# Reworked start-up: memory loaded per tile, first input norm moved ahead of the rotary tables, and a vector-engine reorder in the stick-breaking phase

A Trainium2 kernel in raw Bass, reviewed for correctness before it was run.

## The reference

~~~python
import jax
import jax.numpy as jnp
from jax import lax
import numpy as np
D_MODEL = 1024
BATCH = 1
SEQ = 256
DEPTH = 2
HEAD_DIM = 64
SB_HEADS = D_MODEL // 256
SB_WIDTH = SB_HEADS * HEAD_DIM
CV_WIDTH = D_MODEL // 4
CV_KERNEL = 31
DL_HEADS = D_MODEL // 128
DL_WIDTH = DL_HEADS * HEAD_DIM
MIX_WIDTH = SB_WIDTH + CV_WIDTH + DL_WIDTH
IN_WIDTH = 3 * SB_WIDTH + 2 * CV_WIDTH + 3 * DL_WIDTH
DL_PATTERN = ((128, 1), (512, 4), (2048, 16))
BLOCK = 128
ROPE_THETA = 10000.0
N_MEM = 256
X_HEADS = 4
X_HEAD_DIM = D_MODEL // X_HEADS
D_FF = 2816
FFN_KERNEL = 3
EPS = 1e-6
kernel_name = 'hybrid_stickbreak_conformer_dilated'
def rms_norm(x, g):
    xf = x.astype(jnp.float32)
    y = xf * lax.rsqrt(jnp.mean(xf * xf, axis=-1, keepdims=True) + EPS)
    return (y * g.astype(jnp.float32)).astype(x.dtype)
def layer_norm(x, g, b):
    xf = x.astype(jnp.float32)
    mu = jnp.mean(xf, axis=-1, keepdims=True)
    var = jnp.mean(jnp.square(xf - mu), axis=-1, keepdims=True)
    y = (xf - mu) * lax.rsqrt(var + EPS)
    return (y * g.astype(jnp.float32) + b.astype(jnp.float32)).astype(x.dtype)
def causal_depthwise_conv(x, w, b):
    k_width, ch = w.shape
    y = lax.conv_general_dilated(
        x, w[:, None, :].astype(x.dtype), window_strides=(1,),
        padding=((k_width - 1, 0),), dimension_numbers=('NWC', 'WIO', 'NWC'),
        feature_group_count=ch)
    return y + b.astype(x.dtype)
def rope(x, positions):
    half = x.shape[-1] // 2
    inv_freq = ROPE_THETA ** (-jnp.arange(half, dtype=jnp.float32) / half)
    ang = positions.astype(jnp.float32)[..., None] * inv_freq
    cos = jnp.cos(ang)[:, :, None, :]
    sin = jnp.sin(ang)[:, :, None, :]
    xf = x.astype(jnp.float32)
    x1, x2 = xf[..., :half], xf[..., half:]
    return jnp.concatenate([x1 * cos - x2 * sin, x2 * cos + x1 * sin], axis=-1).astype(x.dtype)
def stick_breaking_attention(q, k, v):
    b_, s_, h_, hd = q.shape
    scale = hd ** -0.5
    qh, kh, vh = (t.transpose(0, 2, 1, 3) for t in (q, k, v))
    outs = []
    for n in range(s_ // BLOCK):
        t0, t1 = n * BLOCK, (n + 1) * BLOCK
        z = jnp.einsum('bhqc,bhkc->bhqk', qh[:, :, t0:t1], kh[:, :, :t1]).astype(jnp.float32) * scale
        t_idx = t0 + jnp.arange(BLOCK)[:, None]
        s_idx = jnp.arange(t1)[None, :]
        before = s_idx < t_idx
        log_keep = jnp.where(before, jax.nn.log_sigmoid(-z), 0.0)
        between = lax.cumsum(log_keep, axis=3, reverse=True) - log_keep
        a = jnp.where(before, jnp.exp(jax.nn.log_sigmoid(z) + between), 0.0)
        outs.append(jnp.einsum('bhqk,bhkc->bhqc', a.astype(vh.dtype), vh[:, :, :t1]))
    o = jnp.concatenate(outs, axis=2)
    return o.transpose(0, 2, 1, 3)
def dilated_branch(q, k, v, window, dilation):
    b_, s_, h_, hd = q.shape
    w_steps = window // dilation
    assert w_steps <= BLOCK
    seq_sub = s_ // dilation
    nb = -(-seq_sub // BLOCK)
    pad_len = nb * BLOCK - seq_sub
    scale = hd ** -0.5
    def to_sub(t):
        t = t.reshape(b_, seq_sub, dilation, h_, hd).transpose(0, 2, 3, 1, 4)
        t = jnp.pad(t, ((0, 0), (0, 0), (0, 0), (0, pad_len), (0, 0)))
        return t.reshape(b_, dilation, h_, nb, BLOCK, hd)
    def with_prev(t):
        prev = jnp.pad(t, ((0, 0), (0, 0), (0, 0), (1, 0), (0, 0), (0, 0)))[:, :, :, :-1]
        return jnp.concatenate([prev, t], axis=4)
    qs = to_sub(q)
    kw = with_prev(to_sub(k))
    vw = with_prev(to_sub(v))
    s = jnp.einsum('brhnqc,brhnkc->brhnqk', qs, kw).astype(jnp.float32) * scale
    qi = jnp.arange(nb)[:, None, None] * BLOCK + jnp.arange(BLOCK)[None, :, None]
    ki = (jnp.arange(nb)[:, None, None] - 1) * BLOCK + jnp.arange(2 * BLOCK)[None, None, :]
    dist = qi - ki
    valid = (dist >= 0) & (dist <= w_steps) & (ki >= 0)
    s = jnp.where(valid, s, -jnp.inf)
    m = jnp.max(s, axis=-1, keepdims=True)
    p = jnp.exp(s - m)
    den = jnp.sum(p, axis=-1, keepdims=True)
    o = jnp.einsum('brhnqk,brhnkc->brhnqc', (p / den).astype(v.dtype), vw)
    lse = (m + jnp.log(den))[..., 0]
    o = o.reshape(b_, dilation, h_, nb * BLOCK, hd)[:, :, :, :seq_sub]
    o = o.transpose(0, 3, 1, 2, 4).reshape(b_, s_, h_, hd)
    lse = lse.reshape(b_, dilation, h_, nb * BLOCK)[:, :, :, :seq_sub]
    lse = lse.transpose(0, 3, 1, 2).reshape(b_, s_, h_)
    return o, lse
def dilated_mixture(q, k, v):
    outs, lses = [], []
    for window, dilation in DL_PATTERN:
        o, lse = dilated_branch(q, k, v, window, dilation)
        outs.append(o)
        lses.append(lse)
    wts = jax.nn.softmax(jnp.stack(lses, axis=-1), axis=-1)
    o = jnp.einsum('bshn,nbshc->bshc', wts, jnp.stack(outs, axis=0).astype(jnp.float32))
    return o.astype(v.dtype)
def conformer_conv(val, gate, cv_w, cv_b, cv_ln_g, cv_ln_b, cv_pw_w, cv_pw_b):
    g = val * jax.nn.sigmoid(gate)
    c = causal_depthwise_conv(g, cv_w, cv_b)
    c = jax.nn.silu(layer_norm(c, cv_ln_g, cv_ln_b))
    return c @ cv_pw_w + cv_pw_b
def hybrid_mixer(h, positions, w_in, cv_w, cv_b, cv_ln_g, cv_ln_b, cv_pw_w, cv_pw_b, w_out):
    b_, s_, _ = h.shape
    u = h @ w_in
    o1 = 3 * SB_WIDTH
    o2 = o1 + 2 * CV_WIDTH
    sb = u[..., :o1].reshape(b_, s_, 3, SB_HEADS, HEAD_DIM)
    cv = u[..., o1:o2]
    dl = u[..., o2:].reshape(b_, s_, 3, DL_HEADS, HEAD_DIM)
    a_out = stick_breaking_attention(sb[:, :, 0], sb[:, :, 1], sb[:, :, 2]).reshape(b_, s_, SB_WIDTH)
    b_out = conformer_conv(cv[..., :CV_WIDTH], cv[..., CV_WIDTH:], cv_w, cv_b, cv_ln_g, cv_ln_b, cv_pw_w, cv_pw_b)
    q = rope(dl[:, :, 0], positions)
    k = rope(dl[:, :, 1], positions)
    c_out = dilated_mixture(q, k, dl[:, :, 2]).reshape(b_, s_, DL_WIDTH)
    return jnp.concatenate([a_out, b_out, c_out], axis=-1) @ w_out
def memory_cross_attention(h, mem_n, wq, wk, wv, wo):
    b_, s_, _ = h.shape
    q = (h @ wq).reshape(b_, s_, X_HEADS, X_HEAD_DIM)
    k = (mem_n @ wk).reshape(b_, -1, X_HEADS, X_HEAD_DIM)
    v = (mem_n @ wv).reshape(b_, -1, X_HEADS, X_HEAD_DIM)
    s = jnp.einsum('bshc,bmhc->bhsm', q, k).astype(jnp.float32) * (X_HEAD_DIM ** -0.5)
    p = jax.nn.softmax(s, axis=-1).astype(v.dtype)
    o = jnp.einsum('bhsm,bmhc->bshc', p, v).reshape(b_, s_, D_MODEL)
    return o @ wo
def conv_ffn(h, w_up, conv_w, conv_b, w_down):
    u = causal_depthwise_conv(h @ w_up, conv_w, conv_b)
    gate, val = u[..., :D_FF], u[..., D_FF:]
    return (jax.nn.gelu(gate, approximate=True) * val) @ w_down
def setup_inputs(seed: int = 0) -> dict:
    key = jax.random.key(seed)
    ks = jax.random.split(key, 32)
    f32 = jnp.float32
    def dense(k, shape, fan_in):
        return jax.random.normal(k, shape, f32) * (fan_in ** -0.5)
    def gain(k, shape):
        return 1.0 + 0.02 * jax.random.normal(k, shape, f32)
    def bias(k, shape):
        return 0.02 * jax.random.normal(k, shape, f32)
    offset = jax.random.randint(ks[2], (BATCH, 1), 0, 1024, dtype=jnp.int32)
    positions = (offset + jnp.arange(SEQ, dtype=jnp.int32)[None, :]).astype(jnp.int32)
    return {
        'x': jax.random.normal(ks[0], (BATCH, SEQ, D_MODEL), f32),
        'mem': jax.random.normal(ks[1], (BATCH, N_MEM, D_MODEL), f32),
        'positions': positions,
        'mix_norm_pre': gain(ks[3], (DEPTH, D_MODEL)),
        'w_in': dense(ks[4], (DEPTH, D_MODEL, IN_WIDTH), D_MODEL),
        'cv_w': dense(ks[5], (DEPTH, CV_KERNEL, CV_WIDTH), CV_KERNEL),
        'cv_b': bias(ks[6], (DEPTH, CV_WIDTH)),
        'cv_ln_g': gain(ks[7], (DEPTH, CV_WIDTH)),
        'cv_ln_b': bias(ks[8], (DEPTH, CV_WIDTH)),
        'cv_pw_w': dense(ks[9], (DEPTH, CV_WIDTH, CV_WIDTH), CV_WIDTH),
        'cv_pw_b': bias(ks[10], (DEPTH, CV_WIDTH)),
        'w_out': dense(ks[11], (DEPTH, MIX_WIDTH, D_MODEL), MIX_WIDTH),
        'mix_norm_post': gain(ks[12], (DEPTH, D_MODEL)),
        'x_norm_pre': gain(ks[13], (DEPTH, D_MODEL)),
        'mem_norm': gain(ks[14], (DEPTH, D_MODEL)),
        'x_wq': dense(ks[15], (DEPTH, D_MODEL, D_MODEL), D_MODEL),
        'x_wk': dense(ks[16], (DEPTH, D_MODEL, D_MODEL), D_MODEL),
        'x_wv': dense(ks[17], (DEPTH, D_MODEL, D_MODEL), D_MODEL),
        'x_wo': dense(ks[18], (DEPTH, D_MODEL, D_MODEL), D_MODEL),
        'x_norm_post': gain(ks[19], (DEPTH, D_MODEL)),
        'ffn_norm_pre': gain(ks[20], (DEPTH, D_MODEL)),
        'ffn_w_up': dense(ks[21], (DEPTH, D_MODEL, 2 * D_FF), D_MODEL),
        'ffn_conv_w': dense(ks[22], (DEPTH, FFN_KERNEL, 2 * D_FF), FFN_KERNEL),
        'ffn_conv_b': bias(ks[23], (DEPTH, 2 * D_FF)),
        'ffn_w_down': dense(ks[24], (DEPTH, D_FF, D_MODEL), D_FF),
        'ffn_norm_post': gain(ks[25], (DEPTH, D_MODEL)),
    }
def reference(x, mem, positions, mix_norm_pre, w_in, cv_w, cv_b, cv_ln_g, cv_ln_b, cv_pw_w, cv_pw_b,
              w_out, mix_norm_post, x_norm_pre, mem_norm, x_wq, x_wk, x_wv, x_wo, x_norm_post,
              ffn_norm_pre, ffn_w_up, ffn_conv_w, ffn_conv_b, ffn_w_down, ffn_norm_post):
    h = x
    for l in range(DEPTH):
        y = hybrid_mixer(rms_norm(h, mix_norm_pre[l]), positions, w_in[l], cv_w[l], cv_b[l],
                         cv_ln_g[l], cv_ln_b[l], cv_pw_w[l], cv_pw_b[l], w_out[l])
        h = h + rms_norm(y, mix_norm_post[l])
        y = memory_cross_attention(rms_norm(h, x_norm_pre[l]), rms_norm(mem, mem_norm[l]),
                                   x_wq[l], x_wk[l], x_wv[l], x_wo[l])
        h = h + rms_norm(y, x_norm_post[l])
        y = conv_ffn(rms_norm(h, ffn_norm_pre[l]), ffn_w_up[l], ffn_conv_w[l], ffn_conv_b[l], ffn_w_down[l])
        h = h + rms_norm(y, ffn_norm_post[l])
    return h
_drawn_inputs = setup_inputs
def setup_inputs(seed=0):
    import zlib
    import numpy as np
    out = dict(_drawn_inputs(seed))
    spreads = {}
    factors = {'cv_ln_g': 3.689,
     'cv_ln_b': 4.655,
     'mix_norm_post': 2.884,
     'x_norm_pre': 3.329,
     'x_norm_post': 3.29,
     'ffn_norm_pre': 2.988,
     'ffn_conv_b': 2.858,
     'ffn_norm_post': 4.114,
     'cv_pw_b': 2.975}
    for name, (base, spread) in spreads.items():
        noise = np.random.default_rng([zlib.crc32(name.encode()), seed]).standard_normal(out[name].shape)
        drawn = base * np.exp(spread * noise) if base else spread * noise
        out[name] = jnp.asarray(drawn.astype(out[name].dtype))
    for name, factor in factors.items():
        out[name] = (out[name] * factor).astype(out[name].dtype)
    return out
~~~

## The kernel before

This version passed the check below.

Parts that the change does not touch are left out, as marked.

~~~python
from contextlib import ExitStack
import numpy as np
import concourse.bass as bass
from concourse import mybir
F32 = mybir.dt.float32
F32R = mybir.dt.float32r
BF16 = mybir.dt.bfloat16
I32 = mybir.dt.int32
ACT = mybir.ActivationFunctionType
ALU = mybir.AluOpType
AX_X = mybir.AxisListType.X
P = 128
DEPTH = 2
D = 1024
SEQ = 256
TOK = SEQ // P
KC = D // P
HD = 64
SB_W, CV_W, DL_W = 256, 256, 512
DL_HEADS = DL_W // HD
CV_K = 31
D_FF = 2816
FFC = D_FF // P
X_HEADS = 4
EPS = 1e-6
NT = 512
HALF = HD // 2
UNITS = 2
GW = UNITS * NT
PER_TILE = KC // UNITS
UP_TILES = 2 * D_FF // NT
DOWN_GROUPS = FFC // UNITS
G_WK0 = 0
G_IN = G_WK0 + PER_TILE
G_DLQ, G_CV, G_DLK, G_DLV, G_SBQK, G_SBV = (G_IN + i * PER_TILE for i in range(6))
G_WK1 = G_SBV + PER_TILE // 2
G_WV0 = G_WK1 + PER_TILE
G_OUT = G_WV0 + PER_TILE
G_WV1 = G_OUT + 2 * PER_TILE
G_XQ = G_WV1 + PER_TILE
G_XO = G_XQ + 2 * PER_TILE
G_UP = G_XO + 2 * PER_TILE
G_DOWN = G_UP + UP_TILES * PER_TILE
GROUPS = G_DOWN + 2 * DOWN_GROUPS
RING = 4
AHEAD = RING - 1
MIX_ORDER = (4, 5, 6, 7, 0, 2, 3, 1)
PC_CVW = 0
PC_CVB = PC_CVW + 2 * CV_K
PC_LNG = PC_CVB + 2
PC_LNB = PC_LNG + 2
PC_PWB = PC_LNB + 2
PC_FW = PC_PWB + 2
PC_FB = PC_FW + 3 * 2 * FFC
PC = PC_FB + 2 * FFC
AW = 3 * P
CC_ID = 0
CC_TRI = CC_ID + P
CC_ONE = CC_TRI + P
CC_SB = CC_ONE + P
CC_NEG = CC_SB + 2 * AW
CC_MUL = CC_NEG + AW
CC_FRQ = CC_MUL + AW
CC = CC_FRQ + HALF
MEM_G, MIX_PRE, MIX_POST, X_PRE, X_POST, FFN_PRE, FFN_POST = range(7)
class Chain:
    def __init__(self, engine, sem):
        self.engine, self.sem, self.n = engine, sem, 0
    def link(self, instruction):
        self.n += 1
        instruction.then_inc(self.sem, 1)
# ... lines 72 to 76 left out
class Signal:
    def __init__(self, sem, per_layer, before=0, unit=1):
        self.sem, self.per_layer, self.before, self.unit, self.made = sem, per_layer, before, unit, 0
    def up(self, instruction):
        self.made += 1
        return instruction.then_inc(self.sem, self.unit)
    def at(self, layer, n):
        return (layer * self.per_layer + (self.before + n)) * self.unit
def hybrid_trunk(nc, x, mem, pos, consts, gains, params, pw, stream, out):
    with ExitStack() as ctx:
        def sb(name, cols, dt=F32):
            return ctx.enter_context(nc.sbuf_tensor(name, [P, cols], dt))
        signals = {}
        def signal(name, per_layer, before=0, unit=1):
            s = Signal(ctx.enter_context(nc.semaphore(name)), per_layer, before, unit)
# ... lines 92 to 96 left out
        h = sb("h", TOK * D)
        xn = sb("xn", TOK * D)
        xT_hi = sb("xT_hi", KC * SEQ, F32R)
        xT_lo = sb("xT_lo", KC * SEQ, F32R)
# ... lines 101 to 103 left out
        mT_lo = sb("mT_lo", KC * SEQ, F32R)
        memn = sb("memn", TOK * D)
        KT = sb("KT", KC * SEQ)
        V = sb("V", TOK * D)
        gpre = sb("gpre", D)
        gpost = sb("gpost", D)
        par = sb("par", PC)
        pww = sb("pww", 2 * CV_W)
        cst = sb("cst", CC)
        trig = sb("trig", TOK * 2 * HALF)
        stat = sb("stat", 96)
        posi = sb("posi", TOK, I32)
        zero = sb("zero", 2, F32R)
        junk = sb("junk", TOK * D, BF16)
        g_bytes = FFC * SEQ * 4
        ARENA = 48 * 1024 // 4
# ... lines 120 to 145 left out
        sb_w = [a.rearrange("p c n -> p (c n)")[:, 0:2 * AW] for a in (dqT, dkT)]
        rows = xn[:, 0:TOK * NT]
        taken[0] = 0
        qT = part(KC * SEQ).rearrange("p (c n) -> p c n", c=KC)
# ... lines 150 to 153 left out
        def bank(name):
            return ctx.enter_context(nc.psum_tensor(name, [P, NT], F32))
        accs = [[bank(f"acc{s}{t}") for t in range(TOK)] for s in range(2)]
        psA = ctx.enter_context(nc.psum_tensor("psAB", [P, 2, NT], F32))
        psAB = [psA[:, 0], psA[:, 1]]
        psC = ctx.enter_context(nc.psum_tensor("psCD", [P, 2, NT], F32))
        psCD = [psC[:, 0], psC[:, 1]]
        up_banks = [[accs[0][0], accs[0][1], accs[1][0], accs[1][1]], psAB + psCD]
        def up_chunk(j, c):
            return up_banks[j % 2][c][:, 0:SEQ] if j else accs[1][c // 2][:, c % 2 * SEQ:(c % 2 + 1) * SEQ]
        attended = accs[1][1][:, 0:SEQ]
        y_banks = [[a[:, :] for a in accs[0]], [a[:, :] for a in accs[1]], psAB]
        ident = cst[:, CC_ID:CC_ID + P]
        tri = cst[:, CC_TRI:CC_TRI + P]
        ones = cst[:, CC_ONE:CC_ONE + P]
        sbmask = cst[:, CC_SB:CC_SB + 2 * AW]
        negm = cst[:, CC_NEG:CC_NEG + AW]
        mult = cst[:, CC_MUL:CC_MUL + AW]
        raw_in = [signal(f"raw_in{s}", GROUPS // RING, unit=16) for s in range(RING)]
        w_hi = signal("w_hi", GROUPS)
        w_lo = signal("w_lo", GROUPS)
        w_used = signal("w_used", GROUPS, before=RING)
        mem_in = signal("mem_in", 0, before=1, unit=16)
        cst_in = signal("cst_in", 0, before=1, unit=16)
        x_in = signal("x_in", 0, before=1, unit=16)
        pos_in = signal("pos_in", 0, before=1, unit=16)
        trig_arg = signal("trig_arg", 0, before=1)
        trig_ready = signal("trig_ready", 0, before=1)
        mgain_in = signal("mgain_in", 0, before=1, unit=16)
        gpre_in = signal("gpre_in", 4, before=1, unit=16)
        gpost_in = signal("gpost_in", 3, before=1, unit=16)
        par_in = signal("par_in", 2, before=2, unit=16)
        mem_sq = signal("mem_sq", 0, before=TOK)
        mem_ms = signal("mem_ms", 0, before=TOK)
        mem_rs = signal("mem_rs", 0, before=TOK)
        mg_done = signal("mg_done", TOK, before=TOK)
        mt_tr = signal("mt_tr", 2 * TOK, before=2 * TOK)
        mt_hi = signal("mt_hi", 2 * TOK, before=2 * TOK)
        mt_lo = signal("mt_lo", 2 * TOK, before=2 * TOK)
        h_ready = signal("h_ready", 3 * 2 * TOK, before=2 * TOK)
        h_sq = signal("h_sq", 3 * 2 * TOK)
        h_ms = signal("h_ms", 3 * TOK)
        h_rs = signal("h_rs", 3 * TOK)
        xn_ready = signal("xn_ready", 3 * 2 * TOK)
        xt_tr = signal("xt_tr", 3 * 2 * TOK)
        xt_hi = signal("xt_hi", 3 * 2 * TOK)
# ... lines 200 to 263 left out
        g_lo = signal("g_lo", UP_TILES)
        zero_set = signal("zero_set", 0, before=1)
        half_set = signal("half_set", 0, before=1)
        dve_chain = ctx.enter_context(nc.semaphore("dve_chain"))
        act_chain = ctx.enter_context(nc.semaphore("act_chain"))
        out_done = signal("out_done", 0, before=TOK, unit=16)
        def st(i, n=1):
            return stat[:, i:i + n]
        S_HSQ, S_HMS, S_HRS, S_H0, S_YSQ, S_YMS, S_YRS, S_Y0, S_POW = 0, 4, 6, 8, 10, 14, 16, 18, 20
        S_MX, S_NB, S_DEN, S_RDEN = 24, 32, 40, 48
        S_BN, S_MV, S_LMS, S_LRS = 56, 68, 72, 74
        S_XMX, S_XNB, S_XDEN, S_XRD = 76, 80, 84, 88
        def chunks(buf, b, t):
            return buf[:, :].rearrange("p (c n) -> p c n", c=KC)[:, 4 * b:4 * b + 4, t * P:(t + 1) * P]
        def blocks(ps, n=4):
            return ps[:, 0:n * P].rearrange("p (c n) -> p c n", c=n)
        block = ctx.enter_context(nc.Block())
        def wait(engine, signal_, layer, n):
            engine.wait_ge(signal_.sem, signal_.at(layer, n))
        def accumulated(engine, layer, groups):
            wait(engine, w_used, layer, groups)
        @block.sync
        def _(sp_):
            tiles = lambda a: a.rearrange("(t p) n -> p t n", p=P)
            mem_in.up(sp_.dma_start(memn[:, :].rearrange("p (t n) -> p t n", t=TOK), tiles(mem)))
            mgain_in.up(sp_.dma_start(gpre[:, :], gains[0, MEM_G, :].partition_broadcast(P)))
            cst_in.up(sp_.dma_start(cst[:, :], consts))
            for s in range(2):
                sp_.dma_start(raw[:, s * GW:(s + 1) * GW], stream[s]).then_inc(raw_in[s].sem, 16)
            x_in.up(sp_.dma_start(h[:, :].rearrange("p (t n) -> p t n", t=TOK), tiles(x)))
            for s in range(2, RING):
                sp_.dma_start(raw[:, s * GW:(s + 1) * GW], stream[s]).then_inc(raw_in[s].sem, 16)
            with sp_.Fori(1, DEPTH * GROUPS // RING) as r:
                for s in range(RING):
                    sp_.wait_ge(w_lo.sem, r * RING + (s + 1 - RING))
                    sp_.dma_start(raw[:, s * GW:(s + 1) * GW], stream[r * RING + s]).then_inc(raw_in[s].sem, 16)
            for s in range(RING):
                sp_.wait_ge(w_lo.sem, DEPTH * GROUPS + s + 1 - RING)
                sp_.dma_start(raw[:, s * GW:(s + 1) * GW], stream[s]).then_inc(raw_in[s].sem, 16)
            for t in range(TOK):
                wait(sp_, h_ready, DEPTH, 2 * (t + 1) - 2 * TOK)
                out_done.up(sp_.dma_start(out[t * P:(t + 1) * P, :], h[:, t * D:(t + 1) * D]))
            for s in range(RING):
                wait(sp_, raw_in[s], DEPTH, 1)
            wait(sp_, out_done, 0, 0)
        @block.gpsimd
        def _(pool):
# ... lines 311 to 322 left out
            for t in range(TOK):
                wait(pool, mem_ms, 0, t - TOK + 1)
                mem_rs.up(rsqrt(S_HRS + t, S_HMS + t))
            wait(pool, mg_done, 0, 0)
            gain(gpre, gpre_in, 0, MIX_PRE)
            def before_sub_layer(l, i, t):
                wait(pool, h_ms, l, TOK * i + t + 1)
                h_rs.up(rsqrt(S_HRS + t, S_HMS + t))
            for t in range(TOK):
                before_sub_layer(0, 0, t)
            with pool.Fori(0, DEPTH) as l:
                def turn(i):
                    for t in range(TOK):
                        wait(pool, y_ms, l, TOK * i + t + 1)
                        y_rs.up(rsqrt(S_YRS + t, S_YMS + t))
                        before_sub_layer(l, i + 1, t)
                wait(pool, xn_ready, l, 2 * TOK)
                gain(gpre, gpre_in, l, X_PRE)
                for t in range(TOK):
                    wait(pool, ln_ms, l, t + 1)
                    ln_rs.up(rsqrt(S_LRS + t, S_LMS + t))
                turn(0)
                wait(pool, h_ready, l, 2 * TOK)
                gain(gpost, gpost_in, l, X_POST)
                wait(pool, xn_ready, l, 4 * TOK)
                gain(gpre, gpre_in, l, FFN_PRE)
                turn(1)
                wait(pool, h_ready, l, 4 * TOK)
                gain(gpost, gpost_in, l, FFN_POST)
                wait(pool, xn_ready, l, 6 * TOK)
                gain(gpre, gpre_in, l + 1, MEM_G)
                wait(pool, mg_done, l, TOK)
                gain(gpre, gpre_in, l + 1, MIX_PRE)
                turn(2)
                wait(pool, h_ready, l, 6 * TOK)
                gain(gpost, gpost_in, l + 1, MIX_POST)
                load_params(l + 1)
            wait(pool, gpre_in, DEPTH, 0)
            wait(pool, gpost_in, DEPTH, 0)
            wait(pool, par_in, DEPTH, 0)
        @block.scalar
        def _(act):
            own = Chain(act, act_chain)
            def memory_hi(l, t, n0=0):
                for b in range(2):
                    wait(act, mt_tr, l, n0 + 2 * t + b + 1)
                    mt_hi.up(act.activation(chunks(mT_hi, b, t), blocks(psCD[b]), ACT.Copy))
            def split_group(l, g):
                s = g % RING
                wait(act, raw_in[s], l, g // RING + 1)
                wait(act, w_used, l, g + 1 - RING)
                w_hi.up(act.activation(whi[:, s * GW:(s + 1) * GW], raw[:, s * GW:(s + 1) * GW], ACT.Copy))
            def squares_h(l, i, t):
                for n in range(2):
                    cols = slice(t * D + n * NT, t * D + (n + 1) * NT)
                    wait(act, h_ready, l, 2 * TOK * (i - 1) + 2 * t + n + 1)
                    h_sq.up(act.activation(junk[:, cols], h[:, cols], ACT.Square, accum_out=st(S_HSQ + 2 * t + n)))
            act.wait_ge(mem_in.sem, 16)
            for t in range(TOK):
                mem_sq.up(act.activation(junk[:, t * D:(t + 1) * D], memn[:, t * D:(t + 1) * D], ACT.Square,
                                         accum_out=st(S_HSQ + t)))
            split_group(0, 0)
            for t in range(TOK):
                memory_hi(0, t, -2 * TOK)
            for g in range(1, RING):
                split_group(0, g)
            act.wait_ge(trig_arg.sem, 1)
            trig_ready.up(act.activation(trig[:, :], trig[:, :], ACT.Sin))
            act.wait_ge(x_in.sem, 16)
            for t in range(TOK):
                squares_h(0, 0, t)
            with act.Fori(0, DEPTH) as l:
                split_to = [RING]
                def split(upto):
                    for g in range(split_to[0], upto + 1):
                        split_group(l, g)
                    split_to[0] = max(split_to[0], upto + 1)
                def square_y(t, n, bank_set):
                    y_sq.up(act.activation(junk[:, t * D + n * NT:t * D + (n + 1) * NT], y_banks[bank_set][t],
                                           ACT.Square, accum_out=st(S_YSQ + 2 * t + n)))
                def squares_first(bank_set, g_end):
                    accumulated(act, l, g_end)
                    for t in range(TOK):
                        square_y(t, 0, bank_set)
                def turn(i, halves, g_end):
                    for n, bank_set, ready, _ in halves:
                        wait(act, y_tile0, l, ready)
                        square_y(0, n, bank_set)
                    split(g_end + 1)
                    squares_h(l, i + 1, 0)
                    for n, bank_set, _, g in halves:
                        accumulated(act, l, g)
# ... lines 415 to 418 left out
                    else:
                        split(g_end + 3)
                        if i == 0:
                            input_hi(i + 1, 0)
                    squares_h(l, i + 1, 1)
                def input_hi(i, t):
                    for b in range(2):
# ... lines 426 to 450 left out
                def p_columns(c):
                    for r in range(2):
# ... lines 453 to 455 left out
                        pT_in.up(act.activation(pT[:, r, :], psCD[r][:, 0:AW], ACT.Copy))
                def mixed_hi(chunk, ready, n, src, bias=None):
                    wait(act, ready, l, n)
                    mix_hi.up(act.activation(oT_hi[:, chunk * SEQ:(chunk + 1) * SEQ], src,
                                             ACT.Copy if bias is None else ACT.Identity,
                                             bias=0.0 if bias is None else bias))
                def softplus_pair(c):
                    wait(act, zs_ready, l, c + 1)
                    if c:
                        wait(act, t_ready, l, c)
                    own.link(act.activation(sp, zs, ACT.Abs))
                    own.link(act.activation(sp, sp, ACT.Exp, scale=-1.0))
                    if c == 0:
                        p_columns(3)
# ... lines 470 to 627 left out
                    gate(j)
                    split(G_UP + (j + 1) * PER_TILE + 1 + AHEAD)
                    gate_gelu(j)
                split(G_DOWN + 7 + AHEAD)
                memory_hi(l, 0)
                split(G_DOWN + 9 + AHEAD)
                memory_hi(l, 1)
                split(G_DOWN + DOWN_GROUPS - 1 + AHEAD)
                squares_first(2, G_DOWN + DOWN_GROUPS)
                split(GROUPS - 1)
                turn(2, [(1, 0, 4, GROUPS)], GROUPS)
                own.clear()
        @block.vector
        def _(dve):
            own = Chain(dve, dve_chain)
            dve.wait_ge(cst_in.sem, 16)
            tiny = lambda c: st(c, TOK)
            zero_set.up(dve.tensor_scalar(zero[:, :], cst[:, CC_ID:CC_ID + 2], 0.0, None, ALU.mult))
            def split_group(l, g):
                s = g % RING
                cols = slice(s * GW, (s + 1) * GW)
                wait(dve, w_hi, l, g + 1)
                w_lo.up(dve.tensor_tensor(wlo[:, cols], raw[:, cols], whi[:, cols].bitcast(F32), ALU.subtract))
            def mean_square(out_col, sq_col):
                return dve.tensor_scalar(st(out_col), st(sq_col), 1.0 / D, EPS, ALU.mult, ALU.add)
            dve.wait_ge(mem_in.sem, 16)
            for t in range(TOK):
                wait(dve, mem_sq, 0, t - TOK + 1)
                mem_ms.up(mean_square(S_HMS + t, S_HSQ + t))
            for t in range(TOK):
                wait(dve, mem_rs, 0, t - TOK + 1)
                own.link(dve.tensor_scalar(memn[:, t * D:(t + 1) * D], memn[:, t * D:(t + 1) * D], st(S_HRS + t), None,
                                           ALU.mult))
            def memory_gain():
                for t in range(TOK):
                    mg_done.up(dve.tensor_tensor(xn[:, t * D:(t + 1) * D], memn[:, t * D:(t + 1) * D], gpre[:, :],
                                                 ALU.mult))
            def memory_lo(l, t, n0=0):
                for b in range(2):
                    wait(dve, mt_hi, l, n0 + 2 * t + b + 1)
                    mt_lo.up(dve.tensor_tensor(chunks(mT_lo, b, t), blocks(psCD[b]), chunks(mT_hi, b, t).bitcast(F32),
                                               ALU.subtract))
            dve.wait_ge(mgain_in.sem, 16)
            memory_gain()
            split_group(0, 0)
            for t in range(TOK):
                memory_lo(0, t, -2 * TOK)
            for g in range(1, RING):
                split_group(0, g)
            scr = arena[:, 0:3 * TOK * 2 * HALF]
            ang, turns_ = scr[:, 0:TOK * 2 * HALF], scr[:, TOK * 2 * HALF:2 * TOK * 2 * HALF]
            posf = scr[:, 2 * TOK * 2 * HALF:2 * TOK * 2 * HALF + TOK]
            dve.wait_ge(pos_in.sem, 16)
            own.link(dve.tensor_copy(posf, posi[:, :]))
            for t in range(TOK):
                for k in range(2):
                    e = dve.tensor_scalar(ang[:, (2 * t + k) * HALF:(2 * t + k + 1) * HALF],
                                          cst[:, CC_FRQ:CC_FRQ + HALF], posf[:, t:t + 1], None, ALU.mult)
            own.link(e)
            for t in range(TOK):
                for k in range(2):
                    cols = slice((2 * t + k) * HALF, (2 * t + k + 1) * HALF)
                    e = dve.tensor_scalar(turns_[:, cols], ang[:, cols], float(1 / (2 * np.pi)), 0.25 if k == 0 else 0.0,
                                          ALU.mult, ALU.add)
            own.link(e)
            nearest = 1.5 * 2.0 ** 23
            own.link(dve.tensor_scalar(turns_, turns_, nearest, -nearest, ALU.add, ALU.add))
            part1 = 6.28125
            part2 = float(np.float32(round((2 * np.pi - part1) * 2 ** 21) / 2 ** 21))
            part3 = float(2 * np.pi - part1 - part2)
            for c in (part1, part2, part3):
                own.link(dve.scalar_tensor_tensor(ang, turns_, -c, ang, ALU.mult, ALU.add))
            for t in range(TOK):
                cols = slice(2 * t * HALF, (2 * t + 1) * HALF)
                e = dve.tensor_scalar(ang[:, cols], ang[:, cols], float(np.pi / 2), None, ALU.add)
            own.link(e)
            pi = 3.1415925
            trig_arg.up(dve.tensor_scalar(trig[:, :], ang, pi, -pi, ALU.min, ALU.max))
            dve.wait_ge(x_in.sem, 16)
            for i in range(2 * TOK):
                h_ready.up(dve.memset(st(S_HSQ + i), 0.0))
            def norm_input(l, i, t):
                wait(dve, h_sq, l, 2 * TOK * i + 2 * (t + 1))
                own.link(dve.tensor_scalar(st(S_H0 + t), st(S_HSQ + 2 * t), 1.0 / D, EPS, ALU.mult, ALU.add))
                h_ms.up(dve.scalar_tensor_tensor(st(S_HMS + t), st(S_HSQ + 2 * t + 1), 1.0 / D, st(S_H0 + t),
                                                 ALU.mult, ALU.add))
            def norm_scale(l, i, t, n_gain):
                wait(dve, gpre_in, l, n_gain)
                wait(dve, h_rs, l, TOK * i + t + 1)
                for n in range(2):
                    cols = slice(t * D + n * NT, t * D + (n + 1) * NT)
                    xn_ready.up(dve.scalar_tensor_tensor(xn[:, cols], h[:, cols], st(S_HRS + t),
                                                         gpre[:, n * NT:(n + 1) * NT], ALU.mult, ALU.mult))
            for t in range(TOK):
                norm_input(0, 0, t)
            for t in range(TOK):
                norm_scale(0, 0, t, 0)
            dve.wait_ge(trig_ready.sem, 1)
            own.clear()
            with dve.Fori(0, DEPTH) as l:
                split_to = [RING]
                def split(upto):
                    for g in range(split_to[0], upto + 1):
                        split_group(l, g)
                    split_to[0] = max(split_to[0], upto + 1)
                def input_lo(i, t):
                    for b in range(2):
                        wait(dve, xt_hi, l, 2 * TOK * i + 2 * t + b + 1)
                        xt_lo.up(dve.tensor_tensor(chunks(xT_lo, b, t), blocks(psCD[b]),
                                                   chunks(xT_hi, b, t).bitcast(F32), ALU.subtract))
                def output_gain(t, n, bank_set):
                    own.link(dve.tensor_tensor(xn[:, t * D + n * NT:t * D + (n + 1) * NT], y_banks[bank_set][t],
                                               gpost[:, n * NT:(n + 1) * NT], ALU.mult))
                def first_half(t):
                    own.link(dve.tensor_scalar(st(S_Y0 + t), st(S_YSQ + 2 * t), 1.0 / D, EPS, ALU.mult, ALU.add))
                def output_first(i, bank_set, g_end, n_gain):
                    accumulated(dve, l, g_end)
                    wait(dve, gpost_in, l, n_gain)
                    for t in range(TOK):
                        wait(dve, y_sq, l, 2 * TOK * i + t + 1)
# ... lines 748 to 750 left out
                def turn(i, halves, g_end):
                    for t in range(TOK):
                        for n, bank_set, counts in halves:
                            wait(dve, y_sq, l, counts[t])
                            if n:
                                y_ms.up(dve.scalar_tensor_tensor(st(S_YMS + t), st(S_YSQ + 2 * t + 1), 1.0 / D,
                                                                 st(S_Y0 + t), ALU.mult, ALU.add))
                            else:
                                first_half(t)
# ... lines 760 to 768 left out
                        else:
# ... lines 770 to 773 left out
                            split(g_end + 3)
                        norm_input(l, i + 1, t)
                        norm_scale(l, i + 1, t, i + 1 if i < 2 else 4)
                def add_output(i, t):
                    wait(dve, y_rs, l, TOK * i + t + 1)
                    for n in range(2):
                        cols = slice(t * D + n * NT, t * D + (n + 1) * NT)
                        h_ready.up(dve.scalar_tensor_tensor(h[:, cols], xn[:, cols], st(S_YRS + t), h[:, cols],
                                                            ALU.mult, ALU.add))
                def rope(bank_set, dst, g_end, roped):
                    accumulated(dve, l, g_end)
                    for t in range(TOK):
# ... lines 786 to 792 left out
                        cs = lambda k: trig[:, (2 * t + k) * HALF:(2 * t + k + 1) * HALF].unsqueeze(1)\
                            .to_broadcast([P, NT // HALF, HALF])
                        dve.tensor_tensor(a3, x3, cs(0), ALU.mult)
                        own.link(dve.tensor_tensor(b3, x3, cs(1), ALU.mult))
                        a4 = ra.rearrange("p (g r j) -> p g r j", r=2, j=HALF)
                        b4 = rb.rearrange("p (g r j) -> p g r j", r=2, j=HALF)
                        d4 = dst[:, t * NT:(t + 1) * NT].rearrange("p (g r j) -> p g r j", r=2, j=HALF)
                        dve.tensor_tensor(d4[:, :, 0], a4[:, :, 0], b4[:, :, 1], ALU.subtract)
                        roped.up(dve.tensor_tensor(d4[:, :, 1], a4[:, :, 1], b4[:, :, 0], ALU.add))
                def scores_max(c):
                    w = 4 * (c % 2)
# ... lines 804 to 814 left out
                def probabilities(c):
                    w = 4 * (c % 2)
                    for r in range(2):
# ... lines 818 to 823 left out
                        den_ready.up(dve.reciprocal(st(S_RDEN + w + 2 * r, 2), st(S_DEN + w + 2 * r, 2)))
                def mixed_lo(n, chunk, src, bias=None):
                    wait(dve, mix_hi, l, n)
                    cols = slice(chunk * SEQ, (chunk + 1) * SEQ)
                    if bias is None:
                        e = dve.tensor_tensor(oT_lo[:, cols], src, oT_hi[:, cols].bitcast(F32), ALU.subtract)
                    else:
                        e = dve.scalar_tensor_tensor(oT_lo[:, cols], src, bias, oT_hi[:, cols].bitcast(F32),
                                                     ALU.add, ALU.subtract)
                    mix_lo.up(e)
                def conv_taps(lo, hi):
                    for j in range(lo, hi):
                        for c in range(2):
# ... lines 837 to 840 left out
                            else:
                                dve.wait_ge(own.sem, own.n - (0 if j == CV_K - 1 and c else 1))
                            e = dve.scalar_tensor_tensor(acc, src, w, acc, ALU.mult, ALU.add)
                            if j < CV_K - 1:
                                own.n += 1
# ... lines 846 to 848 left out
                def sb_masked(c):
                    wait(dve, z_done, l, c + 1)
                    view = lambda a: a.rearrange("p (h n) -> p h n", h=2)
                    zs_ready.up(dve.scalar_tensor_tensor(view(zs), psA[:, :, 0:AW], HD ** -0.5, view(sbmask),
                                                         ALU.mult, ALU.add))
                def sb_keep(c):
                    wait(dve, sp0_ready, l, c + 1)
                    sp_ready.up(dve.scalar_tensor_tensor(sp, zs, 0.0, sp, ALU.max, ALU.add))
                def sb_between(c):
                    wait(dve, b_done, l, c + 1)
                    if c:
                        wait(dve, a_ready, l, c)
                    view = lambda a: a.rearrange("p (h n) -> p h n", h=2)
                    t_ready.up(dve.tensor_tensor(view(tt), psA[:, :, 0:AW], view(zs), ALU.add))
                input_lo(0, 0)
                split(G_DLQ + PER_TILE - 1)
# ... lines 865 to 871 left out
                gpad_in.up(dve.tensor_tensor(gpad[:, :, CV_K - 1:CV_K - 1 + SEQ],
                                             accs[1][0][:, :].rearrange("p (c n) -> p c n", c=2),
                                             sig.rearrange("p (c n) -> p c n", c=2), ALU.mult))
                split(G_DLK + AHEAD)
                conv_taps(1, 3)
                split(G_DLK + 1 + AHEAD)
                conv_taps(3, 5)
                split(G_DLK + 2 + AHEAD)
                conv_taps(5, 7)
                split(G_DLK + 3 + AHEAD)
                rope(0, kr, G_DLK + PER_TILE, k_roped)
                split(G_DLV + AHEAD)
                conv_taps(7, 9)
                split(G_DLV + 1 + AHEAD)
                conv_taps(9, 11)
                split(G_DLV + 2 + AHEAD)
                conv_taps(11, 13)
                split(G_DLV + 3 + AHEAD)
                scores_max(0)
# ... lines 891 to 894 left out
                probabilities(1)
                scores_max(2)
                split(G_SBQK + 2 + AHEAD)
                mixed_lo(1, 4, attended)
                probabilities(2)
                scores_max(3)
                split(G_SBQK + 3 + AHEAD)
                mixed_lo(2, 5, attended)
                probabilities(3)
                conv_taps(13, 16)
                split(G_SBV + AHEAD)
                mixed_lo(3, 6, attended)
                sb_masked(0)
                conv_taps(16, 18)
                split(G_SBV + 1 + AHEAD)
                split(G_WK1 + AHEAD)
                conv_taps(18, 22)
                sb_keep(0)
                mixed_lo(4, 7, attended)
                split(G_WK1 + 1 + AHEAD)
                conv_taps(22, 24)
                sb_between(0)
                split(G_WK1 + 2 + AHEAD)
                conv_taps(24, 26)
                split(G_WK1 + 3 + AHEAD)
                sb_masked(1)
                conv_taps(26, 30)
                sb_keep(1)
                conv_taps(30, CV_K)
                split(G_WV0 + AHEAD)
                for t in range(TOK):
                    wait(dve, ln_tr, l, t + 1)
                    own.link(dve.bn_stats(st(S_BN + 6 * t, 6), psCD[t][:, 0:CV_W]))
                    own.link(dve.bn_aggr(st(S_MV + 2 * t, 2), st(S_BN + 6 * t, 6)))
                    ln_ms.up(dve.tensor_scalar(st(S_LMS + t), st(S_MV + 2 * t + 1), EPS, None, ALU.add))
                split(G_WV0 + 1 + AHEAD)
                for t in range(TOK):
                    wait(dve, ln_rs, l, t + 1)
                    ln_n.up(dve.tensor_scalar(lnn[:, t * CV_W:(t + 1) * CV_W], psCD[t][:, 0:CV_W], st(S_MV + 2 * t),
                                              st(S_LRS + t), ALU.subtract, ALU.mult))
                mixed_lo(5, 0, accs[0][0][:, 0:SEQ])
                sb_between(1)
# ... lines 937 to 947 left out
                def cross_max(hd):
                    wait(dve, xs_done, l, hd + 1)
                    b = hd % 2
                    own.link(dve.tensor_reduce(st(S_XMX + 2 * b, 2),
                                               psAB[b][:, :].rearrange("p (t n) -> p t n", t=TOK), AX_X, ALU.max))
                    xnb.up(dve.tensor_scalar(st(S_XNB + 2 * b, 2), st(S_XMX + 2 * b, 2), -(D // X_HEADS) ** -0.5, None,
                                             ALU.mult))
                def cross_norm(hd):
                    wait(dve, xe_done, l, hd + 1)
                    b = hd % 2
                    own.link(dve.reciprocal(st(S_XRD + 2 * b, 2), st(S_XDEN + 2 * b, 2)))
                    for t in range(TOK):
                        e = dve.tensor_scalar(xp[:, b, t, :], xp[:, b, t, :], st(S_XRD + 2 * b + t), None, ALU.mult)
                    xp_ready.up(e)
                def crossed_lo(hd):
                    wait(dve, xo_hi, l, hd + 1)
                    cols = slice(hd * 2 * SEQ, (hd + 1) * 2 * SEQ)
                    xo_lo.up(dve.tensor_tensor(oT_lo[:, cols], psCD[1][:, :], oT_hi[:, cols].bitcast(F32),
                                               ALU.subtract))
# ... lines 967 to 1019 left out
                split(G_DOWN + 6 + AHEAD)
                wait(dve, gpre_in, l, 3)
                memory_gain()
                split(G_DOWN + 7 + AHEAD)
# ... lines 1024 to 1032 left out
        def _(pe):
            pe.nop().then_inc(w_used.sem, RING)
            pe.wait_ge(cst_in.sem, 16)
            pe.wait_ge(zero_set.sem, 1)
            def flip(dst, src, n=4):
                for i in range(n):
# ... lines 1039 to 1052 left out
            with pe.Fori(0, DEPTH) as l:
                def product(g0, groups, lhs, outs, k0=0, k_of=KC, width=NT, order=None):
                    hi, lo = lhs
                    per = GW // width
# ... lines 1057 to 1093 left out
                def first_product(i, g0, lhs, outs):
                    hi, lo = lhs
                    for t in range(TOK):
# ... lines 1097 to 1114 left out
                        if t == 0 and i == 2:
                            inputs(i, 1)
                def last_product(steps, lhs, k_of, order=None, heads_end=None):
                    hi, lo = lhs
                    for t in range(TOK):
# ... lines 1120 to 1138 left out
                X, O, M = (xT_hi, xT_lo), (oT_hi, oT_lo), (mT_hi, mT_lo)
                acc = [[accs[s][t][:, :] for t in range(TOK)] for s in range(2)]
                def inputs(i, t):
                    for b in range(2):
                        wait(pe, xn_ready, l, 2 * (TOK * i + t) + b + 1)
                        if t:
                            wait(pe, xt_lo, l, 2 * TOK * i + b + 1)
# ... lines 1146 to 1369 left out
                G = (gT_hi, gT_lo)
# ... lines 1371 to 1386 left out
def _weight_groups(a):
    def tiles(w, width=NT):
        k, n = w.shape
        per = GW // width
# ... lines 1391 to 1437 left out
def kernel(**inputs):
# ... lines 1439 to 1451 left out
    aps = [nc.dram_tensor(n, v.shape, mybir.dt.from_np(v.dtype), kind="ExternalInput").ap()
           for n, v in arrays.items()]
    out = nc.dram_tensor("out_dram", (SEQ, D), F32, kind="ExternalOutput").ap()
# ... lines 1455 to 1458 left out
~~~

## The change

The change shortens the path to the first matmuls. Memory arrives as one DMA per 128-row tile so that the sum of squares of tile 0 can start before tile 1 has landed, and the Vector engine no longer waits for the constants before it sets `zero`. The first input norm now runs before the rotary angle work, with the weight splits of groups 1 to 3 placed around it. In the layer loop `sb_keep(0)` moves ahead of one weight split, and the convolution taps are regrouped as 18–21 and 21–24.

~~~diff
--- before.py
+++ after.py
@@ -172,9 +172,9 @@
         raw_in = [signal(f"raw_in{s}", GROUPS // RING, unit=16) for s in range(RING)]
         w_hi = signal("w_hi", GROUPS)
         w_lo = signal("w_lo", GROUPS)
         w_used = signal("w_used", GROUPS, before=RING)
-        mem_in = signal("mem_in", 0, before=1, unit=16)
+        mem_in = signal("mem_in", 0, before=TOK, unit=16)
         cst_in = signal("cst_in", 0, before=1, unit=16)
         x_in = signal("x_in", 0, before=1, unit=16)
         pos_in = signal("pos_in", 0, before=1, unit=16)
         trig_arg = signal("trig_arg", 0, before=1)
@@ -284,9 +284,10 @@
             wait(engine, w_used, layer, groups)
         @block.sync
         def _(sp_):
             tiles = lambda a: a.rearrange("(t p) n -> p t n", p=P)
-            mem_in.up(sp_.dma_start(memn[:, :].rearrange("p (t n) -> p t n", t=TOK), tiles(mem)))
+            for t in range(TOK):
+                mem_in.up(sp_.dma_start(memn[:, t * D:(t + 1) * D], mem[t * P:(t + 1) * P, :]))
             mgain_in.up(sp_.dma_start(gpre[:, :], gains[0, MEM_G, :].partition_broadcast(P)))
             cst_in.up(sp_.dma_start(cst[:, :], consts))
             for s in range(2):
                 sp_.dma_start(raw[:, s * GW:(s + 1) * GW], stream[s]).then_inc(raw_in[s].sem, 16)
@@ -376,22 +377,23 @@
                 for n in range(2):
                     cols = slice(t * D + n * NT, t * D + (n + 1) * NT)
                     wait(act, h_ready, l, 2 * TOK * (i - 1) + 2 * t + n + 1)
                     h_sq.up(act.activation(junk[:, cols], h[:, cols], ACT.Square, accum_out=st(S_HSQ + 2 * t + n)))
-            act.wait_ge(mem_in.sem, 16)
             for t in range(TOK):
+                wait(act, mem_in, 0, t + 1 - TOK)
                 mem_sq.up(act.activation(junk[:, t * D:(t + 1) * D], memn[:, t * D:(t + 1) * D], ACT.Square,
                                          accum_out=st(S_HSQ + t)))
             split_group(0, 0)
             for t in range(TOK):
                 memory_hi(0, t, -2 * TOK)
-            for g in range(1, RING):
+            split_group(0, 1)
+            act.wait_ge(x_in.sem, 16)
+            for t in range(TOK):
+                squares_h(0, 0, t)
+            for g in range(2, RING):
                 split_group(0, g)
             act.wait_ge(trig_arg.sem, 1)
             trig_ready.up(act.activation(trig[:, :], trig[:, :], ACT.Sin))
-            act.wait_ge(x_in.sem, 16)
-            for t in range(TOK):
-                squares_h(0, 0, t)
             with act.Fori(0, DEPTH) as l:
                 split_to = [RING]
                 def split(upto):
                     for g in range(split_to[0], upto + 1):
@@ -639,19 +641,17 @@
                 own.clear()
         @block.vector
         def _(dve):
             own = Chain(dve, dve_chain)
-            dve.wait_ge(cst_in.sem, 16)
             tiny = lambda c: st(c, TOK)
-            zero_set.up(dve.tensor_scalar(zero[:, :], cst[:, CC_ID:CC_ID + 2], 0.0, None, ALU.mult))
+            zero_set.up(dve.memset(zero[:, :].bitcast(F32), 0.0))
             def split_group(l, g):
                 s = g % RING
                 cols = slice(s * GW, (s + 1) * GW)
                 wait(dve, w_hi, l, g + 1)
                 w_lo.up(dve.tensor_tensor(wlo[:, cols], raw[:, cols], whi[:, cols].bitcast(F32), ALU.subtract))
             def mean_square(out_col, sq_col):
                 return dve.tensor_scalar(st(out_col), st(sq_col), 1.0 / D, EPS, ALU.mult, ALU.add)
-            dve.wait_ge(mem_in.sem, 16)
             for t in range(TOK):
                 wait(dve, mem_sq, 0, t - TOK + 1)
                 mem_ms.up(mean_square(S_HMS + t, S_HSQ + t))
             for t in range(TOK):
@@ -671,10 +671,28 @@
             memory_gain()
             split_group(0, 0)
             for t in range(TOK):
                 memory_lo(0, t, -2 * TOK)
-            for g in range(1, RING):
-                split_group(0, g)
+            dve.wait_ge(x_in.sem, 16)
+            for i in range(2 * TOK):
+                h_ready.up(dve.memset(st(S_HSQ + i), 0.0))
+            def norm_input(l, i, t):
+                wait(dve, h_sq, l, 2 * TOK * i + 2 * (t + 1))
+                own.link(dve.tensor_scalar(st(S_H0 + t), st(S_HSQ + 2 * t), 1.0 / D, EPS, ALU.mult, ALU.add))
+                h_ms.up(dve.scalar_tensor_tensor(st(S_HMS + t), st(S_HSQ + 2 * t + 1), 1.0 / D, st(S_H0 + t),
+                                                 ALU.mult, ALU.add))
+            def norm_scale(l, i, t, n_gain):
+                wait(dve, gpre_in, l, n_gain)
+                wait(dve, h_rs, l, TOK * i + t + 1)
+                for n in range(2):
+                    cols = slice(t * D + n * NT, t * D + (n + 1) * NT)
+                    xn_ready.up(dve.scalar_tensor_tensor(xn[:, cols], h[:, cols], st(S_HRS + t),
+                                                         gpre[:, n * NT:(n + 1) * NT], ALU.mult, ALU.mult))
+            split_group(0, 1)
+            for t in range(TOK):
+                norm_input(0, 0, t)
+                norm_scale(0, 0, t, 0)
+                split_group(0, 2 + t)
             scr = arena[:, 0:3 * TOK * 2 * HALF]
             ang, turns_ = scr[:, 0:TOK * 2 * HALF], scr[:, TOK * 2 * HALF:2 * TOK * 2 * HALF]
             posf = scr[:, 2 * TOK * 2 * HALF:2 * TOK * 2 * HALF + TOK]
             dve.wait_ge(pos_in.sem, 16)
@@ -702,27 +720,8 @@
                 e = dve.tensor_scalar(ang[:, cols], ang[:, cols], float(np.pi / 2), None, ALU.add)
             own.link(e)
             pi = 3.1415925
             trig_arg.up(dve.tensor_scalar(trig[:, :], ang, pi, -pi, ALU.min, ALU.max))
-            dve.wait_ge(x_in.sem, 16)
-            for i in range(2 * TOK):
-                h_ready.up(dve.memset(st(S_HSQ + i), 0.0))
-            def norm_input(l, i, t):
-                wait(dve, h_sq, l, 2 * TOK * i + 2 * (t + 1))
-                own.link(dve.tensor_scalar(st(S_H0 + t), st(S_HSQ + 2 * t), 1.0 / D, EPS, ALU.mult, ALU.add))
-                h_ms.up(dve.scalar_tensor_tensor(st(S_HMS + t), st(S_HSQ + 2 * t + 1), 1.0 / D, st(S_H0 + t),
-                                                 ALU.mult, ALU.add))
-            def norm_scale(l, i, t, n_gain):
-                wait(dve, gpre_in, l, n_gain)
-                wait(dve, h_rs, l, TOK * i + t + 1)
-                for n in range(2):
-                    cols = slice(t * D + n * NT, t * D + (n + 1) * NT)
-                    xn_ready.up(dve.scalar_tensor_tensor(xn[:, cols], h[:, cols], st(S_HRS + t),
-                                                         gpre[:, n * NT:(n + 1) * NT], ALU.mult, ALU.mult))
-            for t in range(TOK):
-                norm_input(0, 0, t)
-            for t in range(TOK):
-                norm_scale(0, 0, t, 0)
             dve.wait_ge(trig_ready.sem, 1)
             own.clear()
             with dve.Fori(0, DEPTH) as l:
                 split_to = [RING]
@@ -906,14 +905,14 @@
                 mixed_lo(3, 6, attended)
                 sb_masked(0)
                 conv_taps(16, 18)
                 split(G_SBV + 1 + AHEAD)
+                conv_taps(18, 21)
+                sb_keep(0)
                 split(G_WK1 + AHEAD)
-                conv_taps(18, 22)
-                sb_keep(0)
                 mixed_lo(4, 7, attended)
                 split(G_WK1 + 1 + AHEAD)
-                conv_taps(22, 24)
+                conv_taps(21, 24)
                 sb_between(0)
                 split(G_WK1 + 2 + AHEAD)
                 conv_taps(24, 26)
                 split(G_WK1 + 3 + AHEAD)
~~~

## The check

The check is the build for the chip, then a run in the instruction-level simulator with its race detector on. The run must end, and the outputs must be finite and agree with the reference within bounds. The ways it can end:

A. it passes
B. a data race: two accesses to the same memory (SBUF, PSUM or DRAM) that nothing orders, a PSUM bank conflict among them
C. a semaphore race: a wait that different increments can meet, or an increment or clear that is not ordered with a wait and can change what the wait sees
D. deadlock or hang: instructions wait on each other for ever, whether the build finds the cycle, the simulator stops, or the run times out
E. NaN or inf turns up in an output or on the way
F. wrong values: finite, but they differ from the reference by more than the check allows
G. a read of memory that was never written or still holds another tile's data, or an access out of bounds
H. the build refuses the kernel: no space, an operand or instruction that the hardware rules do not allow, or a check of the builder such as low-precision accumulation
I. the chip stops the program with an error

## The review, before the run

**Memory load (least trusted).** `mem_in` now has `before=TOK, unit=16`. Sync issues two DMAs back to back, both through `mem_in.up(...)`, with no wait between them. ScalarE runs `wait(act, mem_in, 0, t + 1 - TOK)`, which works out to (2 + t + 1 − 2)·16. That is 16 for t = 0 and 32 for t = 1.

The wait for 32 needs both transfers and is sound. The wait for 16 is meant to name the first transfer, but both are in flight and add to the same semaphore. The Trainium skill's DMA page says each transfer's 16 is made of separate per-engine completions. It adds that one issuing engine's DMAs do not complete in FIFO order, so a shared count can reach 16 before the earlier transfer has landed.

Nothing else orders the write of `memn[:, 0:D]` before the first `ACT.Square`. The old code had one DMA and one threshold. Elsewhere the kernel keeps one semaphore per slot for concurrent loads (`raw_in{s}`), and `out_done` is waited on only at its full total. A detector that does not assume ordered DMA completions should object to the wait for 16.

**Dropped waits on VectorE.**
- `mem_in`: VectorE waits for both `mem_sq` counts before it touches `memn`. The second follows ScalarE's wait for 32, so VectorE's own reads are safe.
- `cst_in`: the rotary code reads `cst[:, CC_FRQ:...]` later. PE waits for `cst_in` before its transposes, then `mt_tr` → `memory_hi` → `mt_hi` → `memory_lo` leads to VectorE. The order holds transitively.

**`zero`.** It is an F32R tile now written by `dve.memset(zero[:, :].bitcast(F32), 0.0)`. The bytes are exact zeros and `zero_set` still gates PE. The residual risk is a build rule that an F32R matmul operand must be written as F32R, which the old `tensor_scalar` did.

**Norm moved earlier.**
- `xn`: `norm_scale` overwrites what PE transposed for memory. VectorE has passed all four `mt_hi` waits in `memory_lo`, and these follow `mt_tr`. Safe.
- `S_HSQ`: the memsets follow the `mem_ms` reads and the `mem_rs` waits. ScalarE's squares wait for `h_ready` at 1 to 4, one per memset. Safe.
- `S_HMS`, `S_HRS`: Pool's reads for memory end at `mem_rs`. Its next writes wait for `h_ms`, after the `memn` scaling. Safe.
- `gpre`: Pool reloads it after `mg_done` reaches 2. `norm_scale` waits for `gpre_in` at 16. The X_PRE reload waits for four `xn_ready`. Safe.
- `arena` scratch for the angles: `xn_ready` now precedes this work, but ScalarE still waits for `trig_arg` before its loop and VectorE for `trig_ready` before its own. PE writes PSUM only, and the Pool loop code shown writes no arena. Safe as far as shown.
- `psCD`: every `xn_ready` follows `memory_lo` on VectorE, so PE cannot overwrite unread transposes.

**Progress at start-up.** ScalarE does group 0, `memory_hi`, group 1, squares, groups 2 and 3, then Sin. VectorE does group 0, `memory_lo`, memsets, group 1, norm 0, group 2, norm 1, group 3, angles. VectorE's waits for `w_hi` at 2, 3 and 4 and for `h_sq` at 2 and 4 are all met by earlier ScalarE work. Each group is split once, and `split_to` still starts at RING. No cycle.

**Loop reorder.** Taps 18 to 23 still run exactly once, and the chain distance in `conv_taps` is unchanged because `sb_keep` adds no link. `sb_keep(0)` now precedes the low split of G_WK1+3. A deadlock needs `sp0_ready` to depend on PE consuming that group. VectorE has already split through G_SBV+4 = G_WK1+2, so this is unlikely, though part of ScalarE's order is hidden.

**Numerics.** The arithmetic is unchanged.

Chances: A 14%, B 9%, C 58%, D 4%, E 1%, F 2%, G 1%, H 10%, I 1%.

Forecast: C

## The result

The version failed with a semaphore race.

~~~text
SemaphoreRace: Activation (I-276) waits for semaphore $107 mem_in >= 16, which can be met by SP (I-54) (incremented it to 16) and also by SP (I-55) (incremented it to 32): on hardware the wait may pass after either.
~~~

## The repair

A later version passed the same check. Against the failing version:

~~~diff
--- before.py
+++ after.py
@@ -167,19 +167,19 @@
         tri = cst[:, CC_TRI:CC_TRI + P]
         ones = cst[:, CC_ONE:CC_ONE + P]
         sbmask = cst[:, CC_SB:CC_SB + 2 * AW]
         negm = cst[:, CC_NEG:CC_NEG + AW]
         mult = cst[:, CC_MUL:CC_MUL + AW]
         raw_in = [signal(f"raw_in{s}", GROUPS // RING, unit=16) for s in range(RING)]
         w_hi = signal("w_hi", GROUPS)
         w_lo = signal("w_lo", GROUPS)
         w_used = signal("w_used", GROUPS, before=RING)
-        mem_in = signal("mem_in", 0, before=TOK, unit=16)
+        mem_in = signal("mem_in", 0, before=1, unit=16)
         cst_in = signal("cst_in", 0, before=1, unit=16)
         x_in = signal("x_in", 0, before=1, unit=16)
         pos_in = signal("pos_in", 0, before=1, unit=16)
         trig_arg = signal("trig_arg", 0, before=1)
         trig_ready = signal("trig_ready", 0, before=1)
         mgain_in = signal("mgain_in", 0, before=1, unit=16)
         gpre_in = signal("gpre_in", 4, before=1, unit=16)
         gpost_in = signal("gpost_in", 3, before=1, unit=16)
         par_in = signal("par_in", 2, before=2, unit=16)
@@ -279,20 +279,19 @@
             return ps[:, 0:n * P].rearrange("p (c n) -> p c n", c=n)
         block = ctx.enter_context(nc.Block())
         def wait(engine, signal_, layer, n):
             engine.wait_ge(signal_.sem, signal_.at(layer, n))
         def accumulated(engine, layer, groups):
             wait(engine, w_used, layer, groups)
         @block.sync
         def _(sp_):
             tiles = lambda a: a.rearrange("(t p) n -> p t n", p=P)
-            for t in range(TOK):
-                mem_in.up(sp_.dma_start(memn[:, t * D:(t + 1) * D], mem[t * P:(t + 1) * P, :]))
+            mem_in.up(sp_.dma_start(memn[:, :].rearrange("p (t n) -> p t n", t=TOK), tiles(mem)))
             mgain_in.up(sp_.dma_start(gpre[:, :], gains[0, MEM_G, :].partition_broadcast(P)))
             cst_in.up(sp_.dma_start(cst[:, :], consts))
             for s in range(2):
                 sp_.dma_start(raw[:, s * GW:(s + 1) * GW], stream[s]).then_inc(raw_in[s].sem, 16)
             x_in.up(sp_.dma_start(h[:, :].rearrange("p (t n) -> p t n", t=TOK), tiles(x)))
             for s in range(2, RING):
                 sp_.dma_start(raw[:, s * GW:(s + 1) * GW], stream[s]).then_inc(raw_in[s].sem, 16)
             with sp_.Fori(1, DEPTH * GROUPS // RING) as r:
                 for s in range(RING):
@@ -372,20 +371,20 @@
                 s = g % RING
                 wait(act, raw_in[s], l, g // RING + 1)
                 wait(act, w_used, l, g + 1 - RING)
                 w_hi.up(act.activation(whi[:, s * GW:(s + 1) * GW], raw[:, s * GW:(s + 1) * GW], ACT.Copy))
             def squares_h(l, i, t):
                 for n in range(2):
                     cols = slice(t * D + n * NT, t * D + (n + 1) * NT)
                     wait(act, h_ready, l, 2 * TOK * (i - 1) + 2 * t + n + 1)
                     h_sq.up(act.activation(junk[:, cols], h[:, cols], ACT.Square, accum_out=st(S_HSQ + 2 * t + n)))
+            act.wait_ge(mem_in.sem, 16)
             for t in range(TOK):
-                wait(act, mem_in, 0, t + 1 - TOK)
                 mem_sq.up(act.activation(junk[:, t * D:(t + 1) * D], memn[:, t * D:(t + 1) * D], ACT.Square,
                                          accum_out=st(S_HSQ + t)))
             split_group(0, 0)
             for t in range(TOK):
                 memory_hi(0, t, -2 * TOK)
             split_group(0, 1)
             act.wait_ge(x_in.sem, 16)
             for t in range(TOK):
                 squares_h(0, 0, t)
~~~

## Which parts matter

Each of these was run through the same check:

- only the part of the repair at lines 176 to 176 (from `mem_in = signal("mem_in", 0, before=TOK, unit=16)`) of the failing version: was refused by the build ("AssertionError: mem_in: 2 increments, 1 + 0 expected /   line 1454, in kernel: hybrid_trunk(nc, *aps, out) /   line 1384, in hybrid_trunk: raise AssertionError(f"{name}: {s.made} increments, {s.before} + {s.per_layer} expected")")
- only the part of the repair at lines 288 to 289 (from `for t in range(TOK):`) of the failing version: was refused by the build ("AssertionError: mem_in: 1 increments, 2 + 0 expected /   line 1453, in kernel: hybrid_trunk(nc, *aps, out) /   line 1383, in hybrid_trunk: raise AssertionError(f"{name}: {s.made} increments, {s.before} + {s.per_layer} expected")")
- only the part of the repair at lines 381 to 382 (from `for t in range(TOK):`) of the failing version: failed with a semaphore race, as before
- the repair without its part at lines 176 to 176 (from `mem_in = signal("mem_in", 0, before=TOK, unit=16)`) of the failing version: was refused by the build ("AssertionError: mem_in: 1 increments, 2 + 0 expected /   line 1453, in kernel: hybrid_trunk(nc, *aps, out) /   line 1383, in hybrid_trunk: raise AssertionError(f"{name}: {s.made} increments, {s.before} + {s.per_layer} expected")")
- the repair without its part at lines 288 to 289 (from `for t in range(TOK):`) of the failing version: was refused by the build ("AssertionError: mem_in: 2 increments, 1 + 0 expected /   line 1454, in kernel: hybrid_trunk(nc, *aps, out) /   line 1384, in hybrid_trunk: raise AssertionError(f"{name}: {s.made} increments, {s.before} + {s.per_layer} expected")")
- the repair without its part at lines 381 to 382 (from `for t in range(TOK):`) of the failing version: read memory that it had not written, or went out of bounds ("RuntimeError: Attempt to read data for sbuf tensor memn (id: 17) accessed memory that's uninitialized")

## Why

**The fault.** Two DMAs in flight share one semaphore, and a wait at half of the total is taken to mean that the first has landed. Sync issues them in a loop with nothing between:

`mem_in.up(sp_.dma_start(memn[:, t * D:(t + 1) * D], mem[t * P:(t + 1) * P, :]))`

Each adds 16 to `mem_in`, now declared with `before=TOK, unit=16`. ScalarE then runs `wait(act, mem_in, 0, t + 1 - TOK)`. `Signal.at` gives (0 + 2 + t + 1 − 2)·16, which is 16 for t = 0 and 32 for t = 1.

The sum is right only if the transfers finish in issue order, and no line makes them. Whichever increments bring the count to 16 first let `ACT.Square` on `memn[:, 0:D]` start, even if they come from the transfer that fills the other half.

The tool says this. `mem_in >= 16` "can be met by" SP I-54, which took it to 16, "and also by" SP I-55, which took it to 32. These are the two increments of `mem_in` in code order, and the t = 0 wait is the only one on it at 16 in the code shown. The wait for 32 needs both transfers and is sound.

**The repair.** It has three parts, and the runs show that none stands alone.

- Lines 288 to 289 return to one DMA for both tiles. This takes the second increment away, so the threshold 16 has a single source. Alone, the build refuses it: "mem_in: 1 increments, 2 + 0 expected".
- Line 176 returns `before` to 1. Alone, or left out, it also trips the kernel's own count of increments, an assertion in `hybrid_trunk`. It keeps the declared total equal to the code.
- Lines 381 to 382 put back `act.wait_ge(mem_in.sem, 16)` ahead of the loop. Alone they still fail with a semaphore race, since a wait at 16 over two DMAs remains. Left out, the old formula with `before=1` gives (1 + t + 1 − 2)·16, so t = 0 waits for 0. It passes at once, and the run stops with "Attempt to read data for sbuf tensor memn (id: 17) accessed memory that's uninitialized".

So the removal of the second DMA removes the race, and the other two parts keep count and threshold in step with it. This is a cure: once the single transfer has posted its 16, all of `memn` is there. The price is the early start on tile 0.

**What has nothing to do with it.** The `memset` of `zero`, the dropped `cst_in` and `mem_in` waits on VectorE, the earlier input norm, the new order of the splits and of ScalarE's squares, and the move of `sb_keep(0)` all stay in the repaired version, which passed.

**Other repairs, not run.** Keeping two DMAs and waiting once for 32 before the loop would match how `out_done` is used, where two DMAs are awaited only at their full total. Keeping the per-tile start could use one semaphore per tile, as `raw_in{s}` has one per ring slot.

The evidence does not show which transfer would finish first on a chip.

## On a chip

It could do harm on a chip: the Trainium skill's DMA page says that transfers from one issuing engine need not complete in order, and that two in flight on one semaphore can let a wait pass early, with some partitions seen stale on trn2. By the code, ScalarE would then square stale rows of `memn` and put a wrong sum into `S_HSQ`, and so a wrong memory norm, with no error raised. No chip run of this kernel is shown.

## The review in hindsight

The review forecast C and named the wait the tool named. The step that decided it was to work the wait out as "16 for t = 0 and 32 for t = 1", and then to ask which increments could make up the 16 instead of trusting the sum: "shared count can reach 16 before the earlier transfer has landed."

It also compared the new pattern with the file's own practice: one `raw_in` semaphore per slot, and `out_done` awaited only at its full total. That put the intermediate threshold out of line with the rest of the kernel.

Its second-largest fear among the failures was a build rule about writing the F32R `zero` tile through a bitcast `memset`. The repaired version keeps that line and passed, so it is closed. Its clearance of the moved norm and of the loop reorder is likewise borne out by that pass.

## What to carry to other kernels

When one DMA is split into several on the same semaphore, check each wait below the full total: with the transfers in flight together, an intermediate multiple of 16 does not say which transfer has landed, or that any has in full. Give each transfer that is in flight together with others and must be awaited singly its own semaphore, or wait only for the sum of all. When the number of increments changes, work out every threshold derived from it again: here the kernel's own assertion refused a mismatched count at build time, and a formula left over from the two-DMA form gave a wait for 0.
